# A change to a kernel

A Trainium2 kernel in raw Bass. Each change is traced through the code before it is run; then its result is given, and at the end why.

## The inputs

From the reference program:

~~~python
D_MODEL = 1024
BATCH = 1
SEQ = 128
DEPTH = 2
DEC_BATCH = 1
DEC_SEQ = 256
PAST_LEN = 128
GRID_W = 64
NA_HEADS = 8
NA_HEAD_DIM = 64
NA_WIDTH = NA_HEADS * NA_HEAD_DIM
WIN_R = 8
WIN_C = 16
NA_QB = WIN_C
NA_KBW = 2 * WIN_C
CTX_QBLOCK = 128
NEG_INF = -1e30
RET_HEADS = 4
RET_DK = 64
RET_DV = 128
RET_QK_WIDTH = RET_HEADS * RET_DK
RET_V_WIDTH = RET_HEADS * RET_DV
RET_CHUNK = 64
RET_GN_EPS = 1e-5
ROPE_BASE = 10000.0
RWKV_HEADS = 8
RWKV_N = 64
RWKV_WIDTH = RWKV_HEADS * RWKV_N
RWKV_LORA_W = 64
RWKV_LORA_A = 64
RWKV_LORA_G = 128
RWKV_DECAY_SCALE = 0.606531
RWKV_GN_EPS = 64e-5
RWKV_SIZES = (RWKV_WIDTH, RWKV_WIDTH, RWKV_WIDTH, RWKV_LORA_W, RWKV_LORA_W, RWKV_LORA_A, RWKV_LORA_A, RWKV_LORA_G)
RWKV_SHIFT_WIDTH = 3 * RWKV_WIDTH + 2 * RWKV_LORA_W + 2 * RWKV_LORA_A + RWKV_LORA_G
N_BRANCH = 3
BRANCH_WIDTH = 512
P_IN = 3 * NA_WIDTH + 2 * RET_QK_WIDTH + 2 * RET_V_WIDTH + RWKV_SHIFT_WIDTH + N_BRANCH * D_MODEL
PEER_HEADS = 8
PEER_NKEYS = 128
~~~

The reference program's inputs, by name, type and shape:

~~~text
x_prompt: float32 [1, 128, 1024]
x_sample: float32 [1, 256, 1024]
cache_na_k: float32 [1, 2, 8, 128, 64]
cache_na_v: float32 [1, 2, 8, 128, 64]
state_ret: float32 [1, 2, 2, 4, 64, 128]
state_rwkv: float32 [1, 2, 2, 8, 64, 64]
c: float32 [1, 1024]
c_ctx: float32 [1024]
w_mod: float32 [2, 1024, 6144]
b_mod: float32 [2, 6144]
w_in: float32 [2, 1024, 8064]
na_rpb: float32 [2, 8, 15, 31]
ret_decay_logit: float32 [2, 2, 4]
ret_gn_w: float32 [2, 512]
ret_gn_b: float32 [2, 512]
rwkv_mu: float32 [2, 1920]
rwkv_w0: float32 [2, 2, 512]
rwkv_w_up: float32 [2, 2, 64, 512]
rwkv_a0: float32 [2, 2, 512]
rwkv_a_up: float32 [2, 2, 64, 512]
rwkv_g_up: float32 [2, 128, 512]
rwkv_k_k: float32 [2, 512]
rwkv_k_a: float32 [2, 512]
rwkv_r_k: float32 [2, 8, 64]
rwkv_gn_w: float32 [2, 512]
rwkv_gn_b: float32 [2, 512]
w_br: float32 [2, 3, 512, 1024]
w_out: float32 [2, 1024, 1024]
ln_a_g: float32 [2, 1024]
ln_a_b: float32 [2, 1024]
ln_f_g: float32 [2, 1024]
ln_f_b: float32 [2, 1024]
peer_wq: float32 [2, 1024, 1024]
peer_keys: float32 [2, 8, 2, 128, 64]
peer_u: float32 [2, 16384, 1024]
peer_v: float32 [2, 16384, 1024]
~~~

## The kernel

This version passes the check below. Parts that the changes do not touch are left out, as marked.

~~~python
from contextlib import ExitStack
import numpy as np
import concourse.bass as bass
from concourse import mybir
ALU = mybir.AluOpType
ACT = mybir.ActivationFunctionType
F32 = mybir.dt.float32
U32 = mybir.dt.uint32
BF16 = mybir.dt.bfloat16
X_AXIS = mybir.AxisListType.X
P = 128
D = 1024
KT = D // P
DEPTH = 2
NT = 3
T = NT * P
# ... lines 17 to 19 left out
HN = 8
# ... lines 21 to 33 left out
Q_NA, K_NA, V_NA, Q_RT, K_RT, V_RT, G_RT, R_RW, K_RW, V_RW, W_RW, A_RW, GL_RW = (
    0, 4, 8, 12, 14, 16, 20, 24, 28, 32, 36, 37, 38)
NZ = 39
# ... lines 37 to 45 left out
def shape_constants():
    p = np.arange(P)
    parts = {}
    parts["ident"] = np.eye(P)
    parts["iota"] = np.tile(np.arange(P), (P, 1))
    parts["headsum"] = (p[:, None] // 64 == p[None, :] // 64)
# ... lines 52 to 54 left out
    partner = np.where(first, p + 16, p - 16)
    swap = np.zeros((P, P))
    swap[partner, p] = np.where(first, -1.0, 1.0)
    parts["swap"] = swap
    pos = np.arange(256)
    freqs = (1.0 / (10000.0 ** (np.arange(16, dtype=np.float32) / np.float32(16)))).astype(np.float32)
    axis_pos = np.where(half[:, None] == 0, pos[None] // GRID_W, pos[None] % GRID_W).astype(np.float32)
    ang = (axis_pos * freqs[within % 16][:, None]).astype(np.float32)
    parts["cos"] = np.cos(ang)
    parts["sin"] = np.sin(ang)
    cq, ck = p % GRID_W, np.arange(GRID_W)
    start = np.clip(cq - WIN_C // 2, 0, GRID_W - WIN_C)
    rel = ck[None] - start[:, None]
    parts["window"] = np.where((rel >= 0) & (rel < WIN_C), 0.0, -1e30)
    diff = (p[None, :] - p[:, None]).astype(np.float32)
    parts["dist"] = np.abs(diff)
    parts["tri_f"] = diff >= 0
    parts["tri_b"] = diff <= 0
    parts["far_f"] = P + diff
    parts["far_b"] = P - diff
    parts["age_f"] = np.tile(pos + 1.0, (P, 1))
    parts["age_b"] = np.tile(256.0 - pos, (P, 1))
    parts["left"] = np.stack([127.0 - p, 1.0 * p], 1)
    s = (p % C)[:, None]
    t = np.arange(C)[None]
    parts["before"] = np.concatenate([s < t, s > t], 1)
    parts["upto"] = np.concatenate([s <= t, s >= t], 1)
    lv = []
    for j in range(LEVELS):
        b = 1 << j
        same = (s // (2 * b)) == (t // (2 * b))
        lv += [same & (s // b % 2 == 0) & (t // b % 2 == 1), same & (s // b % 2 == 1) & (t // b % 2 == 0)]
# ... lines 87 to 92 stand in the diff
        cols.append(np.asarray(v, np.float32))
        where[k] = slice(n, n + v.shape[1])
        n += v.shape[1]
    return np.ascontiguousarray(np.concatenate(cols, 1)), where
CONSTS, WHERE = shape_constants()
def build(nc, a, out):
    y_prompt, y_sample, new_na_k, new_na_v, new_state_ret, new_state_rwkv = out
    ctx = ExitStack()
    with ctx:
# ... lines 102 to 104 left out
        def sem(name):
            if name not in sems:
                sems[name] = ctx.enter_context(nc.semaphore(name))
            return sems[name]
        const = sb("const", [P, WHERE["reverse"].start])
        X = sb("X", [P, NT, D])
        hT = sb("hT", [P, KT, T])
        gate = sb("gate", [P, 2, NSEQ, D])
        lnp = sb("lnp", [P, 2, D])
        ring = sb("ring", [P, 2, RING])
        arena = sb("arena", [P, 28672])
        modT = sb("modT", [P, 32, NSEQ])
        silT = sb("silT", [P, 16])
        par = sb("par", [P, NPAR])
        stat = sb("stat", [P, 40])
        decl = sb("decl", [P, 48])
        small = sb("small", [P, 72])
        ps = [ctx.enter_context(nc.psum_tensor(f"ps{i}", [P, 512], F32)) for i in range(6)]
        ps67 = ctx.enter_context(nc.psum_tensor("ps67", [P, 1024], F32))
        ps += [ps67[:, 0:512], ps67[:, 512:1024]]
        def K(name):
            return const[:, WHERE[name]]
        def area(at, n, **kw):
            v = arena[:, at:at + n]
            return v.rearrange(kw.pop("r"), **kw) if kw else v
        ident = K("ident")
        TL = T
        ZT = arena[:, 0:NZ * TL].rearrange("p (z t) -> p z t", t=TL)
        oT = arena[:, NZ * TL:(NZ + 12) * TL].rearrange("p (b z t) -> p b z t", b=3, t=TL)
        TMP = (NZ + 12) * TL
        block = ctx.enter_context(nc.Block())
        chain = {"dve": 0, "act": 0}
        def linker(eng, key):
            def link(ins):
                chain[key] += 1
                ins.then_inc(sem(key + "_chain"), 1)
                eng.wait_ge(sem(key + "_chain"), chain[key])
            return link
# ... lines 143 to 149 left out
        def act_root(act, v):
            turns["act"] += 1
            act.wait_ge(sem("square_ready"), turns["act"])
            nc.scalar.activation(v, v, ACT.Sqrt).then_inc(sem("root_ready"), 1)
        NCHUNK = 12 + 10 + 6 + 3 + 2 + 2
        def chunk_source(l, c):
            if c < 12:
                return a["w_mod"][l].rearrange("(k p) n -> p k n", p=P)[:, :, 512 * c:512 * (c + 1)], KT, 512
            c -= 12
            w_in = a["w_in"][l].rearrange("(k p) n -> p k n", p=P)
            if c < 10:
                w = 512 if c < Z_FULL else NZ * P - 512 * Z_FULL
                return w_in[:, :, 512 * c:512 * c + w], KT, w
            c -= 10
            if c < 6:
                return w_in[:, :, GATE_COL + 512 * c:GATE_COL + 512 * (c + 1)], KT, 512
# ... lines 166 to 171 left out
            return w[l].rearrange("(k p) n -> p k n", p=P)[:, :, 512 * c:512 * (c + 1)], KT, 512
# ... lines 173 to 176 left out
        def chunk_here(eng, l, c):
            n = chunk_no(l, c)
            eng.wait_ge(sem(f"chunk_in{n % 2}"), 16 * (n // 2 + 1))
            _, k, w = chunk_source(l, c)
            return slot(n, k, w)
        def chunk_released(eng, n):
            l, c = divmod(n, NCHUNK)
            if c < 12:
                eng.wait_ge(sem("mod_mm"), 12 * l + c + 1)
            elif c < 22:
                eng.wait_ge(sem("proj"), NZ * l + min(4 * (c - 12) + 4, NZ))
            elif c < 28:
                eng.wait_ge(sem("gate_mm"), 24 * l + 4 * (c - 22) + 4)
# ... lines 190 to 196 stand in the diff
        row_no = [arena[:, 16256 + P * t:16256 + P * (t + 1)].bitcast(U32) for t in range(NT)]
        row_dot, row_gelu, row_g, row_w = ([arena[:, at + P * t:at + P * (t + 1)] for t in range(NT)]
                                           for at in (16640, 17024, 17408, 17792))
        diag = [arena[:, 18176 + P * b:18176 + P * (b + 1)] for b in range(4)]
        product = [arena[:, 18688 + D * b:18688 + D * (b + 1)] for b in range(2)]
        NBUF = 4
        urow = [arena[:, 20736 + D * b:20736 + D * (b + 1)] for b in range(NBUF)]
        vrow = [arena[:, D * b:D * (b + 1)] for b in range(NBUF)]
        NROW = NT * P
        GROUP = 16
        LAG = 32
        STAGE = TMP
        crow = area(STAGE, 128)
        prow = area(STAGE + 128, 128)
        bmod = area(STAGE + 256, 6144)
# ... lines 212 to 219 left out
        NB = TMP
# ... lines 221 to 230 left out
        def ln_rows(pool, l, g, b, which):
            n = 2 * l + which
            if which == 0:
                pool.wait_ge(sem("rw_gate"), l + 1)
            else:
                pool.wait_ge(sem("x_done"), n * NT)
            pool.dma_start(lnp[:, 0, :], a[g][l:l + 1, :].to_broadcast([P, D])).then_inc(sem("ln_in"), 16)
            pool.dma_start(lnp[:, 1, :], a[b][l:l + 1, :].to_broadcast([P, D])).then_inc(sem("ln_in"), 16)
        mrow = area(STAGE + 256 + 6144, 1024, r="p (b n) -> p b n", b=2)
        sil_tmp = area(STAGE + 256 + 6144 + 1024, 32)
        def pe_cond(pe):
            pe.wait_ge(sem("const_in"), 16)
            pe.wait_ge(sem("c_in"), 32)
            nc.tensor.transpose(ps[0][:, 0:16], crow[0:16, :], ident[0:16, 0:16]).then_inc(sem("cond_T"), 1)
# ... lines 245 to 247 left out
        def dve_cond(dve):
            dve.wait_ge(sem("cond_sig"), 1)
            nc.vector.tensor_tensor(silT[:, :].rearrange("p (k s) -> p s k", s=2),
# ... lines 251 to 253 left out
        def pe_mod(pe, l):
            if l == 0:
                pe.wait_ge(sem("cond_sil"), 1)
            pe.wait_ge(sem("param_in"), 16 * (len(PARAMS) + 2) * (l + 1))
            if l:
                pe.wait_ge(sem("peer_res"), 6 * l)
            nc.tensor.transpose(ps[4][:, 0:NPAR], prow[0:NPAR, :], ident[0:NPAR, 0:NPAR]).then_inc(sem("par_T"), 1)
            def finish(c):
                pe.wait_ge(sem("mod_row"), 12 * l + c + 1)
                if c >= 2:
                    pe.wait_ge(sem("mod_out"), 12 * l + c - 1)
                part = c // 2
                dst = ps[2 + c % 2]
# ... lines 267 to 286 stand in the diff
            finish(11)
        def dve_mod(dve, l):
# ... lines 289 to 300 stand in the diff
        def dve_mod_out(dve, l, c):
            dve.wait_ge(sem("mod_spread"), 12 * l + c + 1)
            part = c // 2
# ... lines 304 to 308 left out
            else:
                j = (0, 1, None, 2, 3)[part]
                nc.vector.tensor_scalar(modT[:, 8 * j + 4 * (c % 2):8 * j + 4 * (c % 2) + 4, :],
                                        ps[2 + c % 2][:, 0:8].rearrange("p (z s) -> p z s", s=2),
                                        1.0 if j % 2 else 0.0, None, ALU.add).then_inc(sem("mod_out"), 1)
        XN = TMP
        def xnorm(t):
            return area(XN + D * (t % 2), D)
        def dve_layer_norm(dve, link, dst, src):
            for i in range(2):
                nc.vector.bn_stats(stat[:, 6 * i:6 * i + 6], src[:, 512 * i:512 * (i + 1)]).then_inc(sem("dve_chain"), 1)
                chain["dve"] += 1
            dve.wait_ge(sem("dve_chain"), chain["dve"])
            rsqrt(dve, link, nc.vector.bn_aggr(stat[:, 12:14], stat[:, 0:12]), stat[:, 13:14], EPS, ALU.add)
            return nc.vector.tensor_scalar(dst, src, stat[:, 12:13], stat[:, 13:14], ALU.subtract, ALU.mult)
# ... lines 324 to 339 stand in the diff
                for hh in range(2):
                    q = 2 * t + hh
# ... lines 342 to 358 stand in the diff
                    act.wait_ge(sem("norm_T"), 6 * n + q + 1)
# ... lines 360 to 369 stand in the diff
            pe.wait_ge(sem("h_ready"), 6 * (2 * l + 1))
            if l == 0:
                pe.wait_ge(sem("mod_out"), 12)
            for z in range(NZ):
                c, j = divmod(z, 4)
                if j == 0:
                    w = chunk_here(pe, l, 12 + c)
# ... lines 377 to 381 left out
                for k in range(KT):
                    ins = nc.tensor.matmul(ps[6 + z % 2][:, 0:T], w[:, k, P * j:P * (j + 1)], hT[:, k, :],
                                           start=(k == 0), stop=(k == KT - 1))
# ... lines 385 to 415 left out
        def pe_bias(pe, l, half):
# ... lines 417 to 419 left out
            for i in range(4):
                at = NB + 512 * (4 * half + i)
                ins = nc.tensor.matmul(ps[i][:, :], reverse, arena[:, at:at + 512], start=True, stop=True)
            ins.then_inc(sem("bias_turned"), 1)
        def dve_bias(dve, l, half):
            dve.wait_ge(sem("bias_turned"), 2 * l + half + 1)
            for i in range(4):
                at = NB + 512 * (4 * half + i)
                ins = nc.vector.tensor_tensor(arena[:, at:at + 512].rearrange("p (a b) -> p a b", b=GRID_W),
                                              ps[i][:, :].rearrange("p (a b) -> p a b", b=GRID_W),
                                              K("window").rearrange("p (o b) -> p o b", o=1).to_broadcast([P, 8, GRID_W]),
                                              ALU.add)
            ins.then_inc(sem("bias_ready"), 1)
        def z_ready(eng, l, tiles=NZ):
            n = NZ * l + tiles
            eng.wait_ge(sem("z_act"), (n + 1) // 2)
            eng.wait_ge(sem("z_dve"), n // 2)
# ... lines 437 to 439 left out
        def pool_na(pool, l):
            pool.wait_ge(sem("mod_out"), 12 * (l + 1))
            pool.wait_ge(sem("norm_T"), 6 * (2 * l + 1))
# ... lines 443 to 448 left out
            for h in range(HN):
                for tq in range(2):
                    for r in range(2):
                        at = ((l * HN + h) * 15 + 7 - (2 * tq + r)) * 31 + 15 - 63
                        pool.dma_start(bias[64 * r:64 * r + 64, 2 * h + tq, :].rearrange("p (a b) -> p a b", a=4),
                                       bass.AP(rpb.tensor, at, [[1, 64], [31, 4], [1, 64]])).then_inc(sem("bias_in"), 16)
# ... lines 455 to 460 left out
        def pe_na_start(pe, l):
# ... lines 462 to 464 left out
            for z in range(4):
                ins = nc.tensor.transpose(ps[0][:, P * z:P * (z + 1)], ckin[:, P * z:P * (z + 1)], ident)
            ins.then_inc(sem("na_T"), 1)
            for t in range(NT):
                for z in range(4):
                    ins = nc.tensor.transpose(ps[1 + t][:, P * z:P * (z + 1)], ZT[:, V_NA + z, P * t:P * (t + 1)], ident)
# ... lines 471 to 474 left out
        def pe_na_step(pe, l, n):
# ... lines 476 to 500 left out
            if m >= 0:
# ... lines 502 to 505 left out
                dst = ps[3 + (h // 2) % 2][64 * (h % 2):64 * (h % 2) + 64, P * t:P * (t + 1)]
# ... lines 507 to 513 left out
        def act_na_start(act, l):
            for i, dst in enumerate([ckT.rearrange("p z t -> p (z t)"), vtok[:, 0, :], vtok[:, 1, :], vtok[:, 2, :], ktok0]):
                act.wait_ge(sem("na_T"), 5 * l + i + 1)
                nc.scalar.activation(dst, ps[i][:, :], ACT.Copy).then_inc(sem("na_tok"), 1)
# ... lines 518 to 597 left out
        def pe_ret(pe, l):
# ... lines 599 to 626 left out
            for t in range(NT):
                bank = ps[(6, 7, 0)[t]]
                for h in range(RH):
                    rows = slice(64 * (h % 2), 64 * (h % 2) + 64)
                    dst = bank[:, P * h:P * (h + 1)]
# ... lines 632 to 637 left out
                    for j in range(2):
                        at = 512 * h + 256 * j + i
# ... lines 640 to 706 left out
        def dve_ret(dve, link, l):
# ... lines 708 to 719 left out
            kk = ZT[:, K_RT:K_RT + 2, :]
            nc.vector.tensor_scalar(kk, kk, DH ** -0.5, None, ALU.mult).then_inc(sem("ret_rope"), 1)
# ... lines 722 to 770 left out
        ZW = T * 4
# ... lines 772 to 785 left out
        def unit(i):
            at = 4 * ZW + 512 * i if i < 12 else (TMP + 5 * ZW + 512 * (i - 12) if i < 14 else W_RW * T)
# ... lines 788 to 804 left out
        def dve_shift(dve, link, l, z):
# ... lines 806 to 808 left out
            nc.vector.tensor_tensor(shift[:, 1:T - 1], v[:, 0:T - 2], v[:, 2:T], ALU.add).then_inc(sem("rw_sides"), 1)
# ... lines 810 to 817 left out
        def pool_rwkv(pool, l):
            if l:
                pool.wait_ge(sem("x_done"), 2 * l * NT)
# ... lines 821 to 896 left out
        def pe_rwkv_step(pe, l, m, chunks):
# ... lines 898 to 913 left out
            def v_at(d, z, rows):
                at = 256 * (1 - d if swapped else d) + 64 * z
# ... lines 916 to 1031 left out
        def dve_rwkv(dve, link, l):
# ... lines 1033 to 1042 left out
            for d in range(2):
# ... lines 1044 to 1050 left out
                else:
# ... lines 1052 to 1055 left out
                    nc.vector.tensor_tensor(w_LW, w_L, w_LW, ALU.add).then_inc(sem("rw_L"), 1)
                nc.vector.tensor_tensor(w_B[d], w_kk, w_E, ALU.mult)
                for z in range(4):
                    ins = nc.vector.tensor_scalar(w_K[d][:, z, :], w_E[:, z, :], -1.0, pcol("rwkv_k_a", z), ALU.add, ALU.mult)
                link(ins)
                link(nc.vector.scalar_tensor_tensor(flat(w_K[d]), flat(w_K[d]), 1.0, flat(k_), ALU.add, ALU.mult))
# ... lines 1062 to 1079 left out
            def wide(v):
                return v.rearrange("p (g o) -> p g o", o=1).to_broadcast([P, 24, C])
            link(nc.vector.tensor_reduce(w_tot, w_Og, X_AXIS, ALU.add))
# ... lines 1083 to 1085 left out
            link(nc.vector.tensor_reduce(w_tot, w_sq, X_AXIS, ALU.add))
            rsqrt(dve, link, nc.vector.tensor_scalar(w_tot, w_tot, 1.0 / C, None, ALU.mult), w_tot, RWKV_EPS, ALU.add)
# ... lines 1088 to 1094 left out
            link(nc.vector.tensor_tensor(w_E, w_E, w_N, ALU.add))
# ... lines 1096 to 1099 left out
        def dve_rwkv_step(dve, link, l, m, chunks):
# ... lines 1101 to 1106 left out
                nc.vector.tensor_tensor(part(u_G, d), scores(2 + d, 0), both("before", d), ALU.mult)
# ... lines 1108 to 1114 left out
            def masked(j):
                for d in range(2):
                    lv = K("levels")[:, P * j + 64 * d:P * j + 64 * d + 64].rearrange("p (o t) -> p o t", o=1)
                    nc.vector.tensor_tensor(part(u_Ms[j % 2], d), part(u_A, d), lv.to_broadcast([P, 4, 64]), ALU.mult)\
                        .then_inc(sem("rw_M"), 1)
            eye = K("eye64").rearrange("p (o t) -> p o t", o=1).to_broadcast([P, 4, 64])
            masked(0)
            for j in range(LEVELS):
# ... lines 1123 to 1126 left out
                for d in range(2):
                    def bank(at, d=d):
                        return ps[d][:, at:at + 256].rearrange("p (z t) -> p z t", z=4)
# ... lines 1130 to 1144 left out
            for d in range(2):
                o = w_Oc[:, chunks[d], :]
                link(nc.vector.tensor_tensor(o, o, ps[4][:, 256 * d:256 * (d + 1)], ALU.add))
            dve.wait_ge(sem("rw_S"), m + 1)
            link(nc.vector.tensor_tensor(u_X, u_S, ps[5][:, :], ALU.add))
            for d in range(2):
                e = w_ends[:, d, :, chunks[d]].rearrange("p (z o) -> p z o", o=1).to_broadcast([P, 4, 64])
                ins = nc.vector.tensor_tensor(part(u_S, d), part(u_X, d), e, ALU.mult)
            ins.then_inc(sem("rw_state"), 1)
            dve.wait_ge(sem("rw_state"), m + l + 1 + (1 if m % NS >= 2 else 0))
# ... lines 1155 to 1161 stand in the diff
                    w = chunk_here(pe, l, 22 + z // 4)
                if z == 0:
                    pe.wait_ge(sem("rw_affine"), l + 1)
                if z >= 4:
                    pe.wait_ge(sem("gate_act"), 24 * l + z - 3)
                for k in range(KT):
                    ins = nc.tensor.matmul(ps[z % 4][:, 0:T], w[:, k, P * (z % 4):P * (z % 4) + P], hT[:, k, :],
                                           start=(k == 0), stop=(k == KT - 1))
                ins.then_inc(sem("gate_mm"), 1)
            pe.wait_ge(sem("rw_done"), l + 1)
            for b in range(3):
                w = chunk_here(pe, l, 28 + b)
                for z in range(8):
# ... lines 1175 to 1177 left out
                    for k in range(4):
                        ins = nc.tensor.matmul(ps[4 + n % 4][:, 0:T], w[:, k, P * z:P * (z + 1)], oT[:, b, k, :],
                                               start=(k == 0), stop=(k == 3))
# ... lines 1181 to 1202 stand in the diff
                dve.wait_ge(sem("branch_mm"), 24 * l + n + 1)
                dve.wait_ge(sem("gate_act"), 24 * l + n + 1)
                bank = ps[4 + n % 4][:, 0:T]
                if b == 0:
                    nc.vector.tensor_tensor(merged[:, z, :], bank, g_T[:, n, :], ALU.mult).then_inc(sem("branch_dve"), 1)
# ... lines 1208 to 1210 left out
                ins = nc.vector.tensor_tensor(merged[:, z, :], merged[:, z, :], m_tmp[n % 2], ALU.add)
                if b == 2:
                    ins.then_inc(sem("merged"), 1)
# ... lines 1214 to 1223 stand in the diff
            tmp = res_tmp[which][(t + c) % 2]
# ... lines 1225 to 1239 stand in the diff
        sc = arena[:, 5120:11264].rearrange("p (h s t k) -> p h s t k", h=PH, s=2, t=NT)
        top_v = arena[:, 11264:12032].rearrange("p (t s h k) -> p t s h k", t=NT, s=2, h=PH)
        top_i = arena[:, 12032:12800].bitcast(U32).rearrange("p (t s h k) -> p t s h k", t=NT, s=2, h=PH)
# ... lines 1243 to 1247 left out
        cand_all = arena[:, 12800:12800 + UH * NCAND].rearrange("p (h x) -> p h x", h=UH)
        eqs_all = [arena[:, 13344 + 1024 * s:14368 + 1024 * s] for s in range(2)]
        TOP = 15392
        def tops(at, n, dt=F32):
            v = arena[:, TOP + at:TOP + at + n]
# ... lines 1253 to 1264 left out
        def pool_keys(pool, l):
            pool.wait_ge(sem("x_done"), NT * (2 * l + 1))
            pool.dma_start(keys_in.rearrange("p h (s d) -> p h s d", s=2),
                           a["peer_keys"][l].rearrange("h s k d -> k h s d")).then_inc(sem("keys_in"), 16)
        def pe_select(pe, l):
            pe.wait_ge(sem("h_ready"), 6 * (2 * l + 2))
            pe.wait_ge(sem("keys_in"), 16 * (l + 1))
            for h in range(PH):
                ins = nc.tensor.transpose(ps[h // 4][:, P * (h % 4):P * (h % 4) + P], keys_in[:, h, :], ident)
                if h % 4 == 3:
                    ins.then_inc(sem("keys_turned"), 1)
            def query(h):
                w = chunk_here(pe, l, 33 + h // 4)
                if h >= 2:
                    pe.wait_ge(sem("query_act"), 8 * l + h - 1)
                for k in range(KT):
                    ins = nc.tensor.matmul(ps[4 + h % 2][:, 0:T], w[:, k, P * (h % 4):P * (h % 4) + P], hT[:, k, :],
                                           start=(k == 0), stop=(k == KT - 1))
# ... lines 1283 to 1300 left out
        def act_select(act, l):
            act.wait_ge(sem("x_done"), NT * (2 * l + 1))
# ... lines 1303 to 1337 left out
        def pick(link, s, nh):
# ... lines 1339 to 1342 left out
            link(nc.vector.tensor_tensor(
                e4, e4, tif_all[:, s, 0:nh, :].rearrange("p h (o a) -> p h o a", o=1).to_broadcast([P, nh, TOPK, TOPK]),
# ... lines 1345 to 1347 left out
            while n > 1:
                link(nc.vector.tensor_tensor(e3[:, :, 0:n], e3[:, :, 0:n], e3[:, :, n:2 * n], ALU.add))
                yield
                n //= 2
            link(nc.vector.tensor_tensor(ij[:, s, :].rearrange("p (x o) -> p x o", o=1), e3[:, :, 0:1], e3[:, :, 1:2],
                                         ALU.add))
            yield
        def select_unit(dve, link, l, u):
# ... lines 1356 to 1367 left out
            nc.vector.tensor_tensor(
                cand[:, :, 0:FULL * TOPK].rearrange("p h (a b) -> p h a b", a=FULL),
                top_v[:, t, 0, hs, 0:FULL].rearrange("p h (a o) -> p h a o", o=1).to_broadcast([P, nh, FULL, TOPK]),
                top_v[:, t, 1, hs, :].rearrange("p h (o b) -> p h o b", o=1).to_broadcast([P, nh, FULL, TOPK]), ALU.add)
            yield
            link(nc.vector.tensor_tensor(cand[:, :, FULL * TOPK:NCAND], top_v[:, t, 0, hs, FULL:TOPK],
                                         top_v[:, t, 1, hs, 0:1].to_broadcast([P, nh, TOPK - FULL]), ALU.add))
# ... lines 1375 to 1378 left out
            nc.vector.tensor_tensor(f, f, fmax.rearrange("p (h o) -> p h o", o=1).to_broadcast([P, nh, TOPK]),
# ... lines 1380 to 1389 left out
            nc.vector.tensor_tensor(ff_[:, 0, :], ff_[:, 0, :], tail, ALU.add)
            link(nc.vector.tensor_tensor(ff_[:, 1, :], ff_[:, 1, :], tail, ALU.subtract))
            yield
            for s in range(2):
                link(nc.vector.tensor_tensor(
                    eqs_all[s][:, 0:nx * TOPK].rearrange("p (x a) -> p x a", a=TOPK),
                    ff_[:, s, :].rearrange("p (x o) -> p x o", o=1).to_broadcast([P, nx, TOPK]),
                    K("iota")[:, 0:TOPK].rearrange("p (o a) -> p o a", o=1).to_broadcast([P, nx, TOPK]),
# ... lines 1398 to 1401 left out
            link(nc.vector.scalar_tensor_tensor(ij[:, 0, :], ij[:, 0, :], float(NKEYS), ij[:, 1, :], ALU.mult, ALU.add))
            yield
            nc.vector.tensor_scalar(row_no[t][:, TOPK * h0:TOPK * (h0 + nh)], ij[:, 0, :], float(l * NKEYS * NKEYS),
                                    None, ALU.add).then_inc(sem("chosen"), 1)
            yield
        def dve_softmax(dve, link, l, u):
# ... lines 1408 to 1411 left out
            link(nc.vector.tensor_reduce(fsum, f, X_AXIS, ALU.add))
            link(nc.vector.reciprocal(fsum, fsum))
            link(nc.vector.tensor_tensor(row_g[t][:, TOPK * h0:TOPK * (h0 + nh)].rearrange("p (h k) -> p h k", h=nh), f,
                                         fsum.rearrange("p (h o) -> p h o", o=1).to_broadcast([P, nh, TOPK]), ALU.mult))
        u_rows = a["peer_u"].rearrange("l e d -> (l e) d")
        v_rows = a["peer_v"].rearrange("l e d -> (l e) d")
        def pool_rows(pool, l):
            base = NROW * l
            for n in range(NROW + LAG):
                if n < NROW:
                    t, k = divmod(n, P)
                    if n in UNIT_AT:
                        pool.wait_ge(sem("chosen"), NUNIT * l + UNIT_AT.index(n) + 1)
                    if n >= NBUF:
                        pool.wait_ge(sem("u_used"), base + n - NBUF + 1)
                    pool.indirect_dma_start(urow[n % NBUF], None, u_rows,
                                            bass.IndirectOffsetOnAxis(ap=row_no[t][:, k:k + 1], axis=0))\
                        .then_inc(sem(f"u_in{n % NBUF}"), 16)
                m = n - LAG
                if m >= 0:
                    t, k = divmod(m, P)
                    if m == 0:
                        pool.wait_ge(sem("score_act"), 16 * (l + 1))
                    if m >= NBUF:
                        pool.wait_ge(sem("v_used"), base + m - NBUF + 1)
                    pool.indirect_dma_start(vrow[m % NBUF], None, v_rows,
                                            bass.IndirectOffsetOnAxis(ap=row_no[t][:, k:k + 1], axis=0))\
                        .then_inc(sem(f"v_in{m % NBUF}"), 16)
        def row_here(eng, which, l, n):
            per = NROW // NBUF
            eng.wait_ge(sem(f"{which}_in{n % NBUF}"), 16 * (per * l + n // NBUF + 1))
# ... lines 1443 to 1448 stand in the diff
                dve.wait_ge(sem("row_gelu"), groups * l + c + 1)
                nc.vector.tensor_tensor(row_w[t][:, cols], row_gelu[t][:, cols], row_g[t][:, cols], ALU.mult)\
                    .then_inc(sem("row_w"), 1)
            for _ in select_unit(dve, link, l, 0):
                pass
            for n in range(NROW):
                t, k = divmod(n, P)
# ... lines 1456 to 1461 left out
                if n >= 2:
                    dve.wait_ge(sem("u_used"), base + n - 1)
                nc.vector.tensor_tensor_reduce(product[n % 2].rearrange("p (c d) -> p c d", c=2),
                                               urow[n % NBUF].rearrange("p (c d) -> p c d", c=2), h_bank, 1.0, 0.0, ALU.mult, ALU.add,
# ... lines 1466 to 1469 left out
                    dve_softmax(dve, link, l, u)
                if n % GROUP == 4 and n > GROUP:
                    weigh(n // GROUP - 1)
# ... lines 1473 to 1479 stand in the diff
                t, k = divmod(GROUP * c, P)
                cols = slice(k, k + GROUP)
                if GROUP * c in UNIT_AT:
# ... lines 1483 to 1485 left out
                act.wait_ge(sem("u_used"), NROW * l + GROUP * (c + 1))
                nc.scalar.activation(row_gelu[t][:, cols], row_dot[t][:, cols], ACT.Gelu).then_inc(sem("row_gelu"), 1)
            gelu(0)
            for c in range(groups):
# ... lines 1490 to 1492 left out
                for n in range(GROUP * c, GROUP * (c + 1)):
                    t, k = divmod(n, P)
                    if n >= 4:
# ... lines 1496 to 1501 stand in the diff
            for hh in range(2):
# ... lines 1503 to 1517 stand in the diff
            pe.wait_ge(sem("h_ready"), 6 * (2 * l + 2))
            pe_token_rows(pe, l, 0)
            pe_select(pe, l)
            pe_rows(pe, l)
# ... lines 1522 to 1535 stand in the diff
            sp.dma_start(X[:, 0, :], a["x_prompt"][0]).then_inc(sem("x_in"), 16)
            sp.dma_start(X[:, 1:3, :], a["x_sample"][0].rearrange("(t p) d -> p t d", p=P)).then_inc(sem("x_in"), 16)
            for l in range(DEPTH):
# ... lines 1539 to 1545 left out
        def _(pool):
            pool.dma_start(crow[0:8, :], a["c_ctx"].rearrange("(k p) -> k p", p=P)).then_inc(sem("c_in"), 16)
            pool.dma_start(crow[8:16, :], a["c"][0].rearrange("(k p) -> k p", p=P)).then_inc(sem("c_in"), 16)
            for l in range(DEPTH):
                if l:
                    pool.wait_ge(sem("u_used"), NROW * l)
                for nm, n in PARAMS:
                    pool.dma_start(prow[PAR[nm]:PAR[nm] + n, :], par_srcs[nm](l)).then_inc(sem("param_in"), 16)
                for s in range(2):
                    pool.dma_start(bmod[s:s + 1, :], a["b_mod"][l:l + 1, :]).then_inc(sem("param_in"), 16)
# ... lines 1556 to 1566 left out
            pool.wait_ge(sem("x_done"), 2 * DEPTH * NT)
            pool.dma_start(y_prompt[0], X[:, 0, :]).then_inc(sem("stored"), 16)
            pool.dma_start(y_sample[0].rearrange("(t p) d -> p t d", p=P), X[:, 1:3, :]).then_inc(sem("stored"), 16)
# ... lines 1570 to 1583 left out
        def _(act):
            link = linker(act, "act")
# ... lines 1586 to 1595 left out
        def _(dve):
            link = linker(dve, "dve")
            dve_cond(dve)
            for l in range(DEPTH):
                dve_mod(dve, l)
                dve_norm(dve, link, 2 * l)
                dve_proj(dve, link, l)
# ... lines 1603 to 1609 stand in the diff
       "rwkv_g_up", "rwkv_k_k", "rwkv_k_a", "rwkv_r_k", "rwkv_gn_w", "rwkv_gn_b", "w_br", "w_out", "ln_a_g", "ln_a_b",
       "ln_f_g", "ln_f_b", "peer_wq", "peer_keys", "peer_u", "peer_v"]
OUTS = [(1, 128, 1024), (1, 256, 1024), (1, 2, 8, 128, 64), (1, 2, 8, 128, 64), (1, 2, 2, 4, 64, 128), (1, 2, 2, 8, 64, 64)]
def kernel(**inputs):
# ... lines 1614 to 1617 left out
    for name in INS + ["consts"]:
        x = CONSTS if name == "consts" else np.ascontiguousarray(inputs[name])
# ... lines 1620 to 1625 left out
~~~

## The check

Each version is built for the chip and then run in the instruction-level simulator with its race detector on. The run must end, and the outputs must be finite and agree with the reference within bounds. A version can fail by a data race, a semaphore race, a deadlock, NaN or inf, wrong values, a read of memory that it has not written, or a refusal by the build. The simulator fills memory that was never written with NaN and refuses most reads of bytes that still belong to an earlier tile.

## Change 1, to the kernel above

~~~diff
--- before.py
+++ after.py
@@ -87,6 +87,7 @@
     parts["levels"] = np.concatenate(lv, 1)
     parts["carry"] = np.tile((np.arange(T) % C != 0), (P, 1))
     parts["eye64"] = np.tile(np.eye(C), (2, 1))
+    parts["quarter"] = p[:, None] % 32 == np.arange(2)[None]
     parts["reverse"] = (p[:, None] // 64 == p[None, :] // 64) & (p[:, None] % 64 == 63 - p[None, :] % 64)
     where, cols, n = {}, [], 0
     for k, v in parts.items():
@@ -190,7 +191,7 @@
             elif c < 31:
                 eng.wait_ge(sem("branch_mm"), 8 * (3 * l + c - 28) + 8)
             elif c < 33:
-                eng.wait_ge(sem("out_mm"), NT * (2 * l + c - 31) + NT)
+                eng.wait_ge(sem("out_mm"), 6 * l + c - 31 + 5)
             else:
                 eng.wait_ge(sem("query_mm"), 4 * (2 * l + c - 33) + 4)
         h_bank = ps67[:, :].rearrange("p (c d) -> p c d", c=2)
@@ -267,20 +268,21 @@
                 if part in (2, 5):
                     for s in range(NSEQ):
                         d = dst if s == 0 else ps[5 + c % 2]
-                        ins = nc.tensor.matmul(d[:, :], K("ident")[0:2, s:s + 1].to_broadcast([2, P]),
-                                               mrow[0:2, c % 2, :], start=True, stop=True)
+                        ins = nc.tensor.matmul(d[:, :], K("quarter")[:, s:s + 1].to_broadcast([P, P]),
+                                               mrow[:, c % 2, :], start=True, stop=True)
                 else:
                     for j in range(4):
-                        ins = nc.tensor.transpose(dst[:, 2 * j:2 * j + 2], mrow[0:2, c % 2, P * j:P * (j + 1)],
-                                                  ident[0:2, 0:2])
+                        ins = nc.tensor.matmul(dst[:, 2 * j:2 * j + 2], mrow[:, c % 2, P * j:P * (j + 1)], K("quarter"),
+                                               start=True, stop=True)
                 ins.then_inc(sem("mod_spread"), 1)
             for c in range(12):
                 w = chunk_here(pe, l, c)
                 if c >= 2:
                     pe.wait_ge(sem("mod_row"), 12 * l + c - 1)
                 for k in range(KT):
-                    ins = nc.tensor.matmul(ps[c % 2][0:2, :], silT[:, 2 * k:2 * k + 2], w[:, k, :],
-                                           start=(k == 0), stop=(k == KT - 1))
+                    j = 32 * (k % 4)
+                    ins = nc.tensor.matmul(ps[c % 2][j:j + 2, :], silT[:, 2 * k:2 * k + 2], w[:, k, :],
+                                           start=(k < 4), stop=(k >= 4), tile_position=(0, j))
                 ins.then_inc(sem("mod_mm"), 1)
                 if c:
                     finish(c - 1)
@@ -289,12 +291,16 @@
             dve.wait_ge(sem("param_in"), 16 * (len(PARAMS) + 2) * (l + 1))
             dve.wait_ge(sem("par_T"), l + 1)
             nc.vector.tensor_copy(par[:, :], ps[4][:, 0:NPAR]).then_inc(sem("par_ready"), 1)
+            nc.vector.memset(mrow, 0.0).then_inc(sem("row_clear"), 1)
+            dve.wait_ge(sem("row_clear"), l + 1)
             for c in range(12):
                 dve.wait_ge(sem("mod_mm"), 12 * l + c + 1)
                 if c >= 2:
                     dve.wait_ge(sem("mod_spread"), 12 * l + c - 1)
-                nc.vector.tensor_tensor(mrow[0:2, c % 2, :], ps[c % 2][0:2, :], bmod[0:2, 512 * c:512 * (c + 1)],
-                                        ALU.add).then_inc(sem("mod_row"), 1)
+                nc.vector.tensor_tensor(mrow[0:2, c % 2, :], ps[c % 2][0:2, :], bmod[0:2, 512 * c:512 * (c + 1)], ALU.add)
+                for j in (32, 64, 96):
+                    ins = nc.vector.tensor_copy(mrow[j:j + 2, c % 2, :], ps[c % 2][j:j + 2, :])
+                ins.then_inc(sem("mod_row"), 1)
                 if c:
                     dve_mod_out(dve, l, c - 1)
             dve_mod_out(dve, l, 11)
@@ -324,16 +330,20 @@
         def act_norm_roots(act):
             for t in range(NT):
                 act_root(act, stat[:, 13:14])
+        def dve_norm_tile(dve, n, t):
+            if t == 2:
+                dve.wait_ge(sem("norm_T"), 6 * n + 2)
+            dve_layer_norm(dve, linker(dve, "dve"), xnorm(t), X[:, t, :]).then_inc(sem("normed"), 1)
+            dve.wait_ge(sem("normed"), NT * n + t + 1)
         def dve_norm(dve, link, n):
             if n == 0:
                 dve.wait_ge(sem("x_in"), 32)
             if n % 2 == 0:
                 dve.wait_ge(sem("mod_out"), 12 * (n // 2 + 1))
             for t in range(NT):
-                if t == 2:
-                    dve.wait_ge(sem("norm_T"), 6 * n + 2)
-                dve_layer_norm(dve, link, xnorm(t), X[:, t, :]).then_inc(sem("normed"), 1)
-                dve.wait_ge(sem("normed"), NT * n + t + 1)
+                dve_norm_tile(dve, n, t)
+        def norm_bank(n, q):
+            return ps[4 * (n % 2) + q % 4]
         def pe_norm(pe, n):
             for t in range(NT):
                 pe.wait_ge(sem("normed"), NT * n + t + 1)
@@ -342,17 +352,18 @@
                     if q >= 4:
                         pe.wait_ge(sem("h_ready"), 6 * n + q - 3)
                     for k in range(4):
-                        ins = nc.tensor.transpose(ps[q % 4][:, P * k:P * (k + 1)],
+                        ins = nc.tensor.transpose(norm_bank(n, q)[:, P * k:P * (k + 1)],
                                                   xnorm(t)[:, P * (4 * hh + k):P * (4 * hh + k + 1)], ident)
                     ins.then_inc(sem("norm_T"), 1)
         def act_norm(act, n):
-            act_norm_roots(act)
+            if n % 2 == 0:
+                act_norm_roots(act)
             act.wait_ge(sem("mod_out"), 12 * (n // 2 + 1))
             if n % 2:
                 act.wait_ge(sem("gate_mm"), 24 * (n // 2 + 1))
             elif n:
                 act.wait_ge(sem("tok_T"), 6 * (n // 2))
-            for t in range(NT):
+            def evict(t):
                 s = min(t, 1)
                 for hh in range(2):
                     q = 2 * t + hh
@@ -360,10 +371,20 @@
                     for k in range(4):
                         kk = 4 * hh + k
                         j = 16 * (n % 2)
-                        ins = nc.scalar.activation(hT[:, kk, P * t:P * (t + 1)], ps[q % 4][:, P * k:P * (k + 1)],
+                        ins = nc.scalar.activation(hT[:, kk, P * t:P * (t + 1)], norm_bank(n, q)[:, P * k:P * (k + 1)],
                                                    ACT.Identity, bias=modT[:, j + kk, s:s + 1],
                                                    scale=modT[:, j + 8 + kk, s:s + 1])
                     ins.then_inc(sem("h_ready"), 1)
+            for t in range(NT):
+                if n % 2:
+                    act_root(act, stat[:, 13:14])
+                    act_root(act, stat[:, 13:14])
+                    if t:
+                        evict(t - 1)
+                else:
+                    evict(t)
+            if n % 2:
+                evict(NT - 1)
         def out_wait(eng, q, act_sem, dve_sem):
             eng.wait_ge(sem(act_sem if q % 2 == 0 else dve_sem), q // 2 + 1)
         def pe_proj(pe, l):
@@ -1155,7 +1176,7 @@
         g_T = arena[:, 0:24 * T].rearrange("p (z t) -> p z t", t=T)
         merged = arena[:, 24 * T:32 * T].rearrange("p (z t) -> p z t", t=T)
         m_tmp = [arena[:, TMP + T * b:TMP + T * (b + 1)] for b in range(2)]
-        res_tmp = [[arena[:, at + 512 * b:at + 512 * (b + 1)] for b in range(2)] for at in (TMP + 1024, 0)]
+        res_tmp = [[arena[:, at + 512 * b:at + 512 * (b + 1)] for b in range(2)] for at in (TMP + 2048, 24832)]
         def pe_merge(pe, l):
             for z in range(24):
                 if z % 4 == 0:
@@ -1181,22 +1202,22 @@
                     ins.then_inc(sem("branch_mm"), 1)
             pe.wait_ge(sem("merged"), 8 * (l + 1))
             pe.wait_ge(sem("gate_act"), 24 * (l + 1))
-            for c in range(2):
-                w = chunk_here(pe, l, 31 + c)
-                for t in range(NT):
-                    n = NT * c + t
-                    if n >= 4:
-                        pe.wait_ge(sem("res_dve"), 6 * l + n - 3)
-                    for k in range(KT):
-                        ins = nc.tensor.matmul(ps[n % 4][:, :], merged[:, k, P * t:P * (t + 1)], w[:, k, :],
-                                               start=(k == 0), stop=(k == KT - 1))
-                    ins.then_inc(sem("out_mm"), 1)
+            for n in range(6):
+                t, c = divmod(n, 2)
+                if t == 0:
+                    w_half = [None, None] if c == 0 else w_half
+                    w_half[c] = chunk_here(pe, l, 31 + c)
+                if n >= 4:
+                    pe.wait_ge(sem("res_dve"), 6 * l + n - 3)
+                for k in range(KT):
+                    ins = nc.tensor.matmul(ps[n % 4][:, :], merged[:, k, P * t:P * (t + 1)], w_half[c][:, k, :],
+                                           start=(k == 0), stop=(k == KT - 1))
+                ins.then_inc(sem("out_mm"), 1)
         def act_merge(act, l):
             act.wait_ge(sem("rw_done"), l + 1)
             for z in range(24):
                 act.wait_ge(sem("gate_mm"), 24 * l + z + 1)
                 nc.scalar.activation(g_T[:, z, :], ps[z % 4][:, 0:T], ACT.Sigmoid).then_inc(sem("gate_act"), 1)
-            act_norm_roots(act)
         def dve_merge(dve, link, l):
             for n in range(24):
                 b, z = divmod(n, 8)
@@ -1214,10 +1235,12 @@
                 else:
                     link(ins)
             for n in range(6):
-                c, t = divmod(n, NT)
+                t, c = divmod(n, 2)
                 dve.wait_ge(sem("out_mm"), 6 * l + n + 1)
                 dve_residual(dve, link, ps[n % 4], 0, t, c, "res_dve", 6 * l + n + 1)
-            dve_out_norm(dve, link, l, 0)
+                if c == 1:
+                    dve_out_norm(dve, link, l, 0, t)
+                    dve_norm_tile(dve, 2 * l + 1, t)
         def dve_residual(dve, link, bank, which, t, c, done, value):
             cols = slice(512 * c, 512 * (c + 1))
             x = X[:, t, cols]
@@ -1225,15 +1248,14 @@
             nc.vector.tensor_tensor(tmp, bank[:, :], gate[:, which, min(t, 1), cols], ALU.mult).then_inc(sem(done), 1)
             dve.wait_ge(sem(done), value)
             link(nc.vector.scalar_tensor_tensor(x, x, ALPHA, tmp, ALU.mult, ALU.add))
-        def dve_out_norm(dve, link, l, which):
+        def dve_out_norm(dve, link, l, which, t):
             n = 2 * l + which
-            for t in range(NT):
-                link(dve_layer_norm(dve, link, X[:, t, :], X[:, t, :]))
-                if t == 0:
-                    dve.wait_ge(sem("ln_in"), 32 * (n + 1))
-                link(nc.vector.tensor_tensor(X[:, t, :], X[:, t, :], lnp[:, 0, :], ALU.mult))
-                nc.vector.tensor_tensor(X[:, t, :], X[:, t, :], lnp[:, 1, :], ALU.add).then_inc(sem("x_done"), 1)
-                dve.wait_ge(sem("x_done"), NT * n + t + 1)
+            link(dve_layer_norm(dve, link, X[:, t, :], X[:, t, :]))
+            if t == 0:
+                dve.wait_ge(sem("ln_in"), 32 * (n + 1))
+            link(nc.vector.tensor_tensor(X[:, t, :], X[:, t, :], lnp[:, 0, :], ALU.mult))
+            nc.vector.tensor_tensor(X[:, t, :], X[:, t, :], lnp[:, 1, :], ALU.add).then_inc(sem("x_done"), 1)
+            dve.wait_ge(sem("x_done"), NT * n + t + 1)
         q_T = arena[:, 0:8 * T].rearrange("p (h t) -> p h t", t=T)
         keys_in = arena[:, 3072:4096].rearrange("p (h x) -> p h x", h=PH)
         keys_T = arena[:, 4096:5120].rearrange("p (h k) -> p h k", h=PH)
@@ -1443,6 +1465,12 @@
         def dve_rows(dve, link, l):
             base = NROW * l
             groups = NROW // GROUP
+            def finish_tile(t):
+                dve.wait_ge(sem("v_used"), base + P * (t + 1))
+                for c in range(2):
+                    n = 2 * t + c
+                    dve_residual(dve, link, row_acc(t)[c], 1, t, c, "peer_res", 6 * l + n + 1)
+                dve_out_norm(dve, link, l, 1, t)
             def weigh(c):
                 t, k = divmod(GROUP * c, P)
                 cols = slice(k, k + GROUP)
@@ -1473,7 +1501,10 @@
                 if n == UNIT_AT[u] + TOPK * UNITS[u][2] - 8:
                     for _ in ahead:
                         pass
+                if t and k == LAG + 8:
+                    finish_tile(t - 1)
             weigh(groups - 1)
+            finish_tile(NT - 1)
         def act_rows(act, l):
             groups = NROW // GROUP
             def gelu(c):
@@ -1496,6 +1527,9 @@
                         act.wait_ge(sem("v_used"), NROW * l + n - 3)
                     nc.scalar.activation(diag[n % 4], ident, ACT.Copy, scale=row_w[t][:, k:k + 1])\
                         .then_inc(sem("diag"), 1)
+                    if t and k == 3:
+                        act_root(act, stat[:, 13:14])
+            act_root(act, stat[:, 13:14])
         def pe_token_rows(pe, l, t):
             if t:
                 pe.wait_ge(sem("u_used"), NROW * l + P * t)
@@ -1503,15 +1537,19 @@
                 for k in range(4):
                     ins = nc.tensor.transpose(h_bank[:, hh, P * k:P * (k + 1)], hT[:, 4 * hh + k, P * t:P * (t + 1)], ident)
                 ins.then_inc(sem("tok_T"), 1)
+        def row_acc(t):
+            return ps[2 * (t % 2):2 * (t % 2) + 2]
         def pe_rows(pe, l):
             for n in range(NROW):
                 t, k = divmod(n, P)
                 if k == P - LAG and t < NT - 1:
                     pe_token_rows(pe, l, t + 1)
+                if t == 2 and k == 0:
+                    pe.wait_ge(sem("peer_res"), 6 * l + 2)
                 pe.wait_ge(sem("diag"), NROW * l + n + 1)
                 row_here(pe, "v", l, n)
                 for c in range(2):
-                    ins = nc.tensor.matmul(ps[2 * t + c][:, :], diag[n % 4], vrow[n % NBUF][:, 512 * c:512 * (c + 1)],
+                    ins = nc.tensor.matmul(row_acc(t)[c][:, :], diag[n % 4], vrow[n % NBUF][:, 512 * c:512 * (c + 1)],
                                            start=(k == 0), stop=(k == P - 1))
                 ins.then_inc(sem("v_used"), 1)
         def pe_peer(pe, l):
@@ -1522,14 +1560,8 @@
         def act_peer(act, l):
             act_select(act, l)
             act_rows(act, l)
-            act_norm_roots(act)
         def dve_peer(dve, link, l):
             dve_rows(dve, link, l)
-            dve.wait_ge(sem("v_used"), NROW * (l + 1))
-            for n in range(6):
-                t, c = divmod(n, 2)
-                dve_residual(dve, link, ps[n], 1, t, c, "peer_res", 6 * l + n + 1)
-            dve_out_norm(dve, link, l, 1)
         @block.sync
         def _(sp):
             sp.dma_start(const[:, :], a["consts"][:, 0:WHERE["reverse"].start]).then_inc(sem("const_in"), 16)
@@ -1603,7 +1635,6 @@
                 dve_ret(dve, link, l)
                 dve_rwkv(dve, link, l)
                 dve_merge(dve, link, l)
-                dve_norm(dve, link, 2 * l + 1)
                 dve_peer(dve, link, l)
 INS = ["x_prompt", "x_sample", "cache_na_k", "cache_na_v", "state_ret", "state_rwkv", "c", "c_ctx", "w_mod", "b_mod", "w_in",
        "na_rpb", "ret_decay_logit", "ret_gn_w", "ret_gn_b", "rwkv_mu", "rwkv_w0", "rwkv_w_up", "rwkv_a0", "rwkv_a_up",
~~~

### Trace

1. The hunks, in order.
- Constants: `quarter` [128,2] is added before `reverse`.
- `chunk_released`: the `out_mm` threshold changes for chunk 31.
- `pe_mod`: eight matmuls go to column tiles at partitions 0/32/64/96 of ps[0]/ps[1]. The spread now contracts 128 rows of `mrow` with `quarter`.
- `dve_mod`: `mrow` is cleared, `row_clear` is new, and there are four row pairs per chunk.
- Norm: `dve_norm_tile` is split out, odd norms use ps[4..7], and ACT roots interleave with `evict`.
- `res_tmp` moves from (TMP+1024, 0) to (TMP+2048, 24832).
- `pe_merge`/`dve_merge`: the out projection becomes tile-major, with norms per tile.
- `dve_out_norm` takes t. `finish_tile` runs inside `dve_rows`, roots run inside `act_rows`, `row_acc` reuses ps[0..3], and PE waits on `peer_res`.
- The old tail of `dve_peer` and the late `dve_norm` go.

2. `quarter`. Column s is 1 at partitions s, s+32, s+64 and s+96. It precedes `reverse`, so `const` grows by 2 columns and the `sp` load covers it. Matmul k writes partitions j, j+1 with j = 32*(k%4), start for k<4 and stop for k>=4. In quadrant 0 these are k=0 (start) and k=4. Does k=1's start clear quadrant 0's bits? The Trainium skill's PSUM page says the clear covers the bank times the quadrants written, so it does not. The sums of k and k+4 survive in each quadrant.

3. `mrow`. The 128-row contraction reads rows that no copy writes. `memset(mrow, 0.0)` covers both halves on all partitions, and `row_clear` >= l+1 is awaited before the first row write. PE reads after `mod_row`, posted by the last of the four DVE operations. VectorE is described as a strict FIFO, and all four outputs precede that increment. c=2 rewrites half 0 after `mod_spread` >= 1. Bias enters only at rows 0:2, so it is counted once. This part gives the right sum.

4. Out projection. n=0..5 gives (t,c) = (0,0),(0,1),(1,0),(1,1),(2,0),(2,1). Chunk 31 is last read by n=4, count 5, and `6*l + 0 + 5` is 5. Chunk 32 is last read by n=5, count 6, which matches. Both slots are held until then, and chunk 32 needs only chunk 30 released, by `branch_mm`. Bank n%4: n=4 waits for `res_dve` 1 and n=5 for 2. Both increments come from DVE's tile 0 residuals. No circular wait.

5. Odd norm. Transposes use ps[4..7]; branch products were there, and `merged` is complete before the out matmuls. DVE roots go out_norm t, norm t. ACT serves two for t=0, two for t=1, then evicts 0. For t=2 DVE needs `norm_T` 6n+2, which PE posts after its six out matmuls and tiles 0's `normed`. PE's q=4 needs `h_ready` 6n+1, which evict(0) posts before the last two roots. This closes. `xnorm` occupies 19584..21632, and the merge `res_tmp[0]` at 21632..22656 is disjoint from it. `m_tmp` at 19584..20352 is consumed before.

6. Peer rows: can the early `finish_tile(0)` deadlock? DVE reaches it after row 168 (t=1, k=40). ACT stops at n=131 for `act_root`, having issued diag 131, so PE can raise `v_used` to 132. Pool must have passed m=135 to issue u row 168, and that needs `v_used` >= 135-4+1 = 132. It is met exactly. `v_used` >= 128 is met too. For t=2: ACT stops after 259, so `v_used` reaches 260, and pool's m=263 needs 260. At DVE row 164, `weigh(9)` needs gelu(9); whether that is ahead of ACT's group 8 loop lies in left-out lines 1490-1492. The order of `ln_rows` and `pool_rows` on the pool queue is also left out.

7. Accumulator banks. Tile 0 uses ps[0],[1], tile 1 ps[2],[3], tile 2 ps[0],[1] again. PE waits `peer_res` >= 6l+2 at t=2, k=0. The residual multiply that posts it is the last read of those banks. Closed.

8. The new `res_tmp[1]`. Buffers are 24832..25344 and 25344..25856. While rows run, `urow` ends at 20736+4096 = 24832, so gathers do not touch it. Who else owns those columns? `STAGE = TMP` = 51*384 = 19584, and `bmod = area(STAGE + 256, 6144)` is 19840..25984. The whole of `res_tmp[1]` lies inside `bmod`, in its columns 4992..6016. `mrow` begins at 25984, outside.

9. When is `bmod` loaded for l=1? The pool stream has
`if l: pool.wait_ge(sem("u_used"), NROW * l)`
then the PARAMS, then `pool.dma_start(bmod[s:s+1, :], ...)` for partitions 0 and 1. The threshold is 384. Row 383 of layer 0 posts the 384th `u_used`, after which DVE runs `weigh(groups - 1)` and only then `finish_tile(NT - 1)`. That call waits for `v_used` 384 and runs `dve_residual(..., 1, 2, c, ...)`, writing and reading 24832..25856 on all 128 partitions.

10. Does another wait hold the pool back? Its last printed act in `pool_rows` is m=383, which needs `v_used` >= 380, not 384 and not `peer_res`. `ln_rows` for which=1 waits x_done = 3 in layer 0, a count from the first half. The next printed wait on the whole layer, `x_done` 2*l*NT, sits in `pool_rwkv`, later than the `bmod` load. On the other side, DVE waits `param_in` for l=1 only in `dve_mod`, after `finish_tile(2)`. So neither side waits for the other. Before the change `res_tmp[1]` was at 0..1024, outside `bmod`, and `u_used` was enough.

11. Does something cover the tile 0 and 1 calls? Those residuals precede the 384th `u_used` in DVE order, so only tile 2 is exposed. There, DMA writes on partitions 0,1 meet DVE writes and reads of the same bytes. The damage could be a wrong product or a spoiled bias; the unordered pair exists regardless of timing.

12. Ranking. The column tiling, banks and ACT/pool counts hold on the printed lines. The overlap of `res_tmp[1]` with the next layer's `bmod` has no ordering semaphore on either side and occurs at the layer 0 to 1 boundary. A possible hang from an unseen pool order is weaker. The forecast is a data race in SBUF between the `b_mod` DMA and the last tile's residual.

Verdict before the run: it fails with a data race (chance of passing: 7 in 100).

### Result

The version failed with a data race.

~~~text
RaceCondition: Single-core race (core 0)
WRITE(arena) without proper synchronization with prior op WRITE(arena) that updates param_in to 368, but this WRITE only waited on param_in >= 192. The prior op is SDMA packets on SWDGE queue 0 (qPoolDynamic) engines 0,1,2,3,4,5,6,7,8,9,10,11,12,13,14,15 (#859 on engine 0).
Prior Instruction I-3370 :  PL DMACopy out=[dt.float32@arena_set+19840:[[28672, 1], [384, 16], [1, 384]]] in=[dt.float32@in_b_mod_set+6144:[[384, 16], [1, 1], [1, 384]]] queue=qPoolDynamic mode=Copy oob_is_err=True cce_op=AluOpType.bypass single_packet=False ant_dge_precooked=False  update:S[param_in]+=16
Current Instruction I-25369 : DVE TensorTensor wait:S[v_used]>=384 out=[dt.float32@arena_set+24832:[[28672, 128], [1, 512]]] in=[dt.float32@ps0_set:[[512, 128], [1, 512]], dt.float32@gate_set+3072:[[4096, 128], [1, 512]]] op=AluOpType.mult  update:S[peer_res]++1
~~~

## Trying a fix

Steps 8 to 11 found this: DMA I-3370 writes `bmod` from 19840 (`param_in` 368) after `u_used` 384 alone, and DVE I-25369 writes `res_tmp[1]` at 24832. Pool must await `x_done` 6, which follows both tile 2 residuals; `peer_res` precedes their last read.

~~~diff
--- before.py
+++ after.py
@@ -1582,4 +1582,5 @@
                 if l:
                     pool.wait_ge(sem("u_used"), NROW * l)
+                    pool.wait_ge(sem("x_done"), 2 * NT * l)
                 for nm, n in PARAMS:
                     pool.dma_start(prow[PAR[nm]:PAR[nm] + n, :], par_srcs[nm](l)).then_inc(sem("param_in"), 16)
~~~

`x_done` 6 comes after the linked residual read of `res_tmp[1]`, so the layer 1 `bmod` load is ordered behind it. DVE asks for layer 1 parameters only later, and all gathers for `v_used` 384 are already issued, so no circular wait appears. The next increment, 7, needs this load through `param_in`. The remaining risk is a second fault in layer 1, such as a left-out user of `mrow` or `res_tmp`; it weighs little. Chance of passing: 85 in 100.

The patched version passed the check.

The run passes with the pool's wait on `x_done` added; the patched version was not run on a chip. The wait cures the fault, because `x_done` 6 follows the last use of `res_tmp[1]` in layer 0. It gives up the overlap of layer 1's `prow` and `bmod` loads with the end of tile 2, although `prow` shares no bytes with the scratch. Another place to mend is the scratch address, outside `bmod`.

## Why change 1 failed

Two accesses of the same bytes from different queues, at least one of them a write, need an order between them that semaphores carry, and a count posted before the last use of those bytes does not order that use. The rule comes from the code and the message. Before the change the address alone protected these lines.

A chip would be exposed too: the Trainium skill's architecture overview calls unsynced access to the same memory a real hazard. The actual damage is not run.

The trace in hindsight. The forecast before the first run was right. Steps 8 to 10 decided it and hold: the overlap with `bmod`, the pool's early wait, and the absence of any order between the two sides. The message confirms the tile 2 residual of layer 0 that step 11 singled out.

Step 6 left the order of gelu(9) and the pool queue to unprinted lines. The patched version, which differs from the failing one in a single added pool wait, ran to the end. An added wait cannot remove a hang over those lines, so in the simulator that doubt is settled. Step 10's placing of the `pool_rwkv` wait after the load also rests partly on left-out lines; the message agrees with it.

To carry over. When a change moves a scratch buffer inside a shared arena, list every name covering the new bytes, including the next layer's prefetch targets, and compare the prefetch's wait with the last use of the scratch.
